# A change to a kernel

A Trainium2 kernel in raw Bass for eight cores. Each change is traced through the code before it is run; then its result is given, and at the end why.

## The inputs

From the reference program:

~~~python
D_MODEL = 1024
BATCH = 1
SEQ = 1024
DEPTH = 2
GRID_W = 64
CTX_LEN = 256
CONV_WIDTH = 512
CONV_K = 3
N_HEADS = 8
N_KV_HEADS = 2
GROUP = N_HEADS // N_KV_HEADS
HEAD_DIM = 64
ATTN_WIDTH = N_HEADS * HEAD_DIM
KV_WIDTH = N_KV_HEADS * HEAD_DIM
WINDOW = 128
BLOCK = 128
ROPE_THETA = 10000.0
ROPE_FREQS = HEAD_DIM // 4
EPS = 1e-6
NEG = -1e30
IN_COLS = 4 * CONV_WIDTH + 2 * ATTN_WIDTH + 2 * KV_WIDTH + 2 * D_MODEL
kernel_name = "hybrid_conv_swa_dit_block"
_drawn_inputs = setup_inputs
def setup_inputs(seed: int = 0) -> dict:
    key = jax.random.key(seed)
    ks = jax.random.split(key, 14)
    nrm = jax.random.normal
    f32 = jnp.float32
    return {
        "x": nrm(ks[0], (BATCH, SEQ, D_MODEL), f32),
        "c": nrm(ks[1], (BATCH, D_MODEL), f32),
        "ctx": nrm(ks[2], (BATCH, CTX_LEN, D_MODEL), f32),
        "c_ctx": nrm(ks[3], (D_MODEL,), f32),
        "norm_w": 1.0 + 0.02 * nrm(ks[4], (DEPTH, D_MODEL), f32),
        "w_mod": nrm(ks[5], (DEPTH, D_MODEL, 3 * D_MODEL), f32) * (0.5 * D_MODEL ** -0.5),
        "b_mod": 0.01 * nrm(ks[6], (DEPTH, 3 * D_MODEL), f32),
        "w_in": nrm(ks[7], (DEPTH, D_MODEL, IN_COLS), f32) * D_MODEL ** -0.5,
        "conv_w": nrm(ks[8], (DEPTH, CONV_K, CONV_WIDTH), f32) * CONV_K ** -0.5,
        "w_a_out": nrm(ks[9], (DEPTH, CONV_WIDTH, D_MODEL), f32) * CONV_WIDTH ** -0.5,
        "w_b_out": nrm(ks[10], (DEPTH, ATTN_WIDTH, D_MODEL), f32) * ATTN_WIDTH ** -0.5,
        "attn_sink": 0.5 * nrm(ks[11], (DEPTH, N_HEADS), f32),
        "w_o": nrm(ks[12], (DEPTH, D_MODEL, D_MODEL), f32) * D_MODEL ** -0.5,
        "final_norm_w": 1.0 + 0.02 * nrm(ks[13], (D_MODEL,), f32),
    }
def setup_inputs(seed=0):
    import zlib
    import numpy as np
    out = dict(_drawn_inputs(seed))
    spreads = {}
    factors = {'ctx': 5.613, 'norm_w': 7.302, 'b_mod': 6.476, 'attn_sink': 8.0, 'final_norm_w': 2.742}
    for name, (base, spread) in spreads.items():
        noise = np.random.default_rng([zlib.crc32(name.encode()), seed]).standard_normal(out[name].shape)
        drawn = base * np.exp(spread * noise) if base else spread * noise
        out[name] = __import__('jax').numpy.asarray(drawn.astype(out[name].dtype))
    for name, factor in factors.items():
        out[name] = (out[name] * factor).astype(out[name].dtype)
    return out
~~~

## The kernel

This version passes the check below. Parts that the changes do not touch are left out, as marked.

~~~python
import concourse.bass as bass
import numpy as np
from concourse import mybir
from contextlib import ExitStack
F32 = mybir.dt.float32
F32R = mybir.dt.float32r
BF16 = mybir.dt.bfloat16
ACT = mybir.ActivationFunctionType
ALU = mybir.AluOpType
AX = mybir.AxisListType
CORES = 8
D, SEQ, CTX, DEPTH, GRID_W = 1024, 1024, 256, 2, 64
CONV, CONV_K, HEADS, KV_HEADS, HD = 512, 3, 8, 2, 64
ATT, BLK, EPS, NEG = HEADS * HD, 128, 1e-6, -1e30
SCALE = HD ** -0.5
P = 128
KT = D // P
CT = CONV // P
PAIRS = HEADS // 2
BANK = 512
# ... lines 21 to 27 left out
WIN = 5 * BLK
LAT = 3 * BLK
MAIN = LAT + 2
OUTER = WIN - MAIN
HALF = OUTER // 2
STORE = MAIN + CTX
MIX = LAT + CTX
KEYS = WIN + CTX
# ... lines 36 to 40 left out
V_CW = V_BM + DEPTH * 3 * KT
V_FN = V_CW + DEPTH * CONV_K * CT
# ... lines 43 to 45 left out
GATES, LATE = KT // 2, 3 * KT
V_ALL = V_SEL + 4 * GATES
RAW = 4
WS = 3
# ... lines 50 to 58 stand in the diff
LAST_LATE = 2
FREE_MID = 3
M_ORDER = [(d, n) for d in range(KT - 2) for n in range(2)] + [(d, n) for n in range(2) for d in (KT - 2, KT - 1)]
class Part:
# ... lines 63 to 68 stand in the diff
        self.kind, self.layer, self.i, self.split = kind, layer, i, split
        self.parts = []
# ... lines 71 to 80 left out
        self.n, self.tiles, self.group = n, tiles, group
# ... lines 82 to 90 left out
    def early(self):
        return self.n < KT
# ... lines 93 to 96 left out
        self.n, self.layer, self.pair, self.block = n, layer, pair, block
        lat = block < CTX_BLK
        self.keys = ([block - 1, block, block + 1] if lat else []) + [CTX_BLK, CTX_BLK + 1]
# ... lines 100 to 105 left out
        self.part = Part(2 * BLK)
class Plan:
# ... lines 108 to 112 left out
    def new_tile(self, kind, layer, i, split=False):
# ... lines 114 to 116 left out
    def pair(self, layer, a, b, size=1):
        if not self.groups or len(self.groups[-1].pairs) == self.groups[-1].size:
            self.groups.append(Group(len(self.groups), size))
        tiles = [self.new_tile("mod", layer, a), self.new_tile("mod", layer, b)]
# ... lines 121 to 124 left out
        t = self.new_tile(kind, layer, i, layer == 0 or kind in "vk")
        lead = False
        if kind in "vk":
# ... lines 128 to 131 left out
        elif kind in ("wa", "wb"):
# ... lines 133 to 136 left out
        elif kind in ("C", "U"):
# ... lines 138 to 140 left out
        t.parts = [Part(*span) for span in spans]
# ... lines 142 to 149 left out
    def build(self):
        it = self.items
        due = []
        for layer in range(DEPTH):
# ... lines 154 to 192 left out
            def queries(pair):
                slots = self.tile("q", layer, pair)
                return slots, [("stack", slots[0][1], n) for n in range(len(slots))]
            if layer == 0:
                k, v = self.tile("k", 0, 0), self.tile("v", 0, 0)
# ... lines 198 to 219 stand in the diff
                it += [("stack", keys, 2), ("vturn", 0)] + stacks
                fill(3)
# ... lines 222 to 270 left out
                    self.late.append(self.new_tile("mod", 1, j))
# ... lines 272 to 291 left out
    def place_late(self):
        it = self.items
        first = it.index(("silu",)) + 1
# ... lines 295 to 304 left out
        for j, (t, s) in enumerate(passes):
            t.passes.append(j)
# ... lines 307 to 312 stand in the diff
        self.raw_before = {}
        for n, item in enumerate(self.items):
# ... lines 315 to 327 left out
            if item[0] == "slot":
                item[1].ends = n
                if item[1].begins is None:
# ... lines 331 to 336 stand in the diff
                    part.s, part.bank, part.off, with_.frees = with_.s, with_.bank, with_.w, False
                elif item[0] == "slot" and (item[1].layer, item[1].kind, item[1].i) == (0, "q", 0):
                    part.s, part.bank, slots = slots, BANKS + item[2], slots + 1
                else:
                    part.s, part.bank, part.turn = slots, ring % BANKS, ring // BANKS
# ... lines 342 to 348 stand in the diff
                if t.kind == "wo":
                    part.square, squares = squares, squares + 1
# ... lines 351 to 353 left out
                if t.kind in ("Z", "zb"):
# ... lines 355 to 361 stand in the diff
                part = self.find("wo", 0, KT - 1).parts[item[2]]
# ... lines 363 to 366 left out
        self.split = [t for t in self.tiles if t.split]
# ... lines 368 to 370 left out
        at = {}
# ... lines 372 to 383 stand in the diff
                after, low = placed[t.u]
# ... lines 385 to 399 left out
        early = {t.raw for group in self.groups if group.early() for t in group.tiles()}
# ... lines 401 to 431 left out
    def last(self, kind, layer, i=None, n=-1):
        return [t for t in self.tiles if t.kind == kind and t.layer == layer
                and i in (None, t.i)][-1].parts[n]
    def find(self, kind, layer, i):
        return next(t for t in self.tiles if (t.kind, t.layer, t.i) == (kind, layer, i))
def norm_parts(layer):
    if layer == 0:
        return [("x", 0, MAIN, 0), ("x", MAIN, CTX, MAIN), ("o", 0, OUTER, STORE)]
    return [("x", 1, LAT, 1), ("x", MAIN, CTX, MAIN)]
# ... lines 441 to 446 left out
def build(nc, plan, xa_in, vec_in, sil_in, cos_in, sin_in, mask_in, wt, out):
    stack = ExitStack()
    with stack:
        def sb(name, shape, dt=F32):
            return stack.enter_context(nc.sbuf_tensor(name, shape, dt))
# ... lines 452 to 459 left out
        ident, ident_b, ones = sb("ident", [P, P]), sb("ident_b", [P, P], BF16), sb("ones", [P, P])
        mask = sb("mask", [P, 6, BLK], BF16)
        cos_s, sin_s = sb("cos_s", [P, WIN]), sb("sin_s", [P, WIN])
        eps = sb("eps", [P, 1])
        vec = sb("vec", [P, V_ALL])
        silu_t, silu_p = sb("silu_t", [P, 2 * KT]), sb("silu_p", [P, KT, SHIFTS + ROWS])
# ... lines 466 to 471 stand in the diff
            sb(n, [P, 2, 2]) for n in ("mx", "negm", "sinkin", "sinkexp", "rsum", "rden"))
# ... lines 473 to 479 stand in the diff
        mid, kS, v_all, silu_b = (z6[n] for n in ("mid", "kS", "v_all", "silu_b"))
        z5 = zone([("early", [P, EARLY, KT * P], F32)], [("fourth", [P, 2, KT * P], F32R)],
                  [("szb", [P, PAIRS, MIX], F32)])
        early, fourth, szb = z5["early"], z5["fourth"], z5["szb"]
# ... lines 484 to 504 left out
        yS, xa, yf, h_own, x_own = (z1[n] for n in ("yS", "xa", "yf", "h_own", "x_own"))
        vraw, k_raw, k_shuf, k_out, m = (z1[n] for n in ("vraw", "k_raw", "k_shuf", "k_out", "m"))
        hO, mask_f, prob, pt, q_st, tanh_b, x1 = (
            z3[n] for n in ("hO", "mask_f", "prob", "pt", "q_st", "tanh_b", "x1"))
        acc, sq, hf = (z4[n] for n in ("acc", "sq", "hf"))
        cbs, cus, cvs, ths = ([z4[n], z1[n + "1"]] for n in ("cb", "cu", "cv", "th"))
        pp = stack.enter_context(nc.psum_tensor("pp", [P, BANKS, BANK], F32))
        pS = stack.enter_context(nc.psum_tensor("pS", [P, 3 * BANK], F32))
        pM = stack.enter_context(nc.psum_tensor("pM", [P, BANK], F32))
        def sem(name):
            return stack.enter_context(nc.semaphore(name))
        def sems(name, n):
            return [sem(f"{name}{i}") for i in range(n)]
        const_ready, vec_got, tab_got, silu_tanh, silu_ready, mask_ready, nsink_ready, half_bias = (
            sem(n) for n in ("const_ready", "vec_got", "tab_got", "silu_tanh", "silu_ready",
                             "mask_ready", "nsink_ready", "half_bias"))
        silu_got, late_tanh, late_silu, late_sum = (
            sem(n) for n in ("silu_got", "late_tanh", "late_silu", "late_sum"))
        x_got = sems("x_got", XCHUNKS)
# ... lines 524 to 526 left out
        slot_read = sems("slot_read", BANKS + 2)
        row_done, rows_kept, mod_done, modv_ready, moda_ready, modg_ready, own_t, own_ready = (
            sem(n) for n in ("row_done", "rows_kept", "mod_done", "modv_ready", "moda_ready", "modg_ready",
                             "own_t", "own_ready"))
        sq_ready, sqv_ready, sq_used, sq_added, sum_done, rms_ready, rstd_ready, spread_done, acc_ready = (
            sem(n) for n in ("sq_ready", "sqv_ready", "sq_used", "sq_added", "sum_done", "rms_ready", "rstd_ready",
# ... lines 533 to 538 stand in the diff
        v_turned, v_hi, v_lo = sem("v_turned"), sem("v_hi"), sem("v_lo")
        scores_done, mx_ready, negm_ready, sinkin_ready, exp_done, den_ready, rden_ready, p_ready = (
            sem(n) for n in ("scores_done", "mx_ready", "negm_ready", "sinkin_ready", "exp_done",
# ... lines 542 to 544 left out
        tanh_done, pads_zero, conv_step, y_hi, y_lo = (
            sem(n) for n in ("tanh_done", "pads_zero", "conv_step", "y_hi", "y_lo"))
# ... lines 547 to 550 left out
        def wait(eng, s, value):
            if value > 0:
                eng.wait_ge(s, value)
        def wait_summed(eng, part):
            eng.wait_ge(mm_done, part.s + 1)
        def wait_read(eng, part):
# ... lines 557 to 564 stand in the diff
            else:
                eng.wait_ge(kv_ready, part.kv + 1)
# ... lines 567 to 585 left out
            return 2 * i
# ... lines 587 to 607 stand in the diff
        def raw_tile(t):
# ... lines 609 to 649 left out
        def rope_places(t, part):
            if t.kind == "k":
                at = part.pos - CTX if part.src == "o" else part.pos
                places = [(k_raw, part.pos), (k_shuf, at), (k_out, at)]
            else:
                places = [(tensor, part.pos) for tensor in (q_raw, q_shuf, q_out)]
            if part.rope is None:
                places = places[:1]
            return [tensor[:, at:at + part.w] for tensor, at in places]
# ... lines 659 to 670 left out
        def key_cols(t, part):
            if part.src == "o":
                return [(0, 0, HALF), (HALF, HALF + MAIN, HALF)]
            if part.col == MAIN:
                return [(0, WIN, CTX)]
            return [(0, HALF + part.col, part.w)]
# ... lines 677 to 685 left out
        def _(sp):
            def load(t):
# ... lines 688 to 690 left out
                elif t.slot >= RAW + MORE + EARLY and plan.after_attention(t, before):
                    wait_summed(sp, x_av[0])
                    if t.slot >= RAW + MORE + EARLY + FREE_MID:
                        sp.wait_ge(late_sum, plan.passes)
                elif before:
# ... lines 696 to 706 stand in the diff
                    sp.dma_start(mask_f[:], mask_in).then_inc(tab_got, 16)
            for h in range(2):
                sp.wait_ge(out_ready, h + 1)
# ... lines 710 to 713 left out
        def _(pool):
            for t, value in ((silu_p, 0.0), (ident, 0.0), (ident_b, 0.0), (ones, 1.0), (eps, EPS)):
                pool.memset(t[:], value).then_inc(const_ready, 1)
            pool.wait_ge(const_ready, 3)
            for mat in (ident, ident_b):
# ... lines 719 to 724 stand in the diff
                for t in plan.split_after.get(n, []):
                    if t.ws_before() is not None:
                        wait_used(act, plan.split[t.ws_before()])
                    wait_raw(act, t)
                    act.activation(halves(t, 0), raw_tile(t), ACT.Copy).then_inc(w_hi, 1)
            def wait_roped(t, part):
# ... lines 731 to 737 stand in the diff
                    act.wait_ge(scores_done, steps_before(1, 0))
# ... lines 739 to 747 left out
            def stack_q(t, part):
                wait_roped(t, part)
# ... lines 750 to 756 stand in the diff
                act.activation(q_st[HD:P, 1, cols], r[HD:P], ACT.Copy).then_inc(st_hi, 1)
# ... lines 758 to 768 left out
            for at, item in enumerate(plan.items):
                kind = item[0]
                if kind == "silu":
                    act.wait_ge(silu_got, 16)
                    act.activation(tanh_b[:], silu_b[:], ACT.Tanh, scale=0.5).then_inc(late_tanh, 1)
                    act.wait_ge(late_silu, 1)
# ... lines 775 to 781 stand in the diff
                    wait(act, sq_used, k - 2)
                    act.activation(to, xa[:, k, :], ACT.Square).then_inc(sq_ready, 1)
                elif kind == "stat":
                    layer, n = item[1:]
# ... lines 786 to 798 stand in the diff
                elif kind == "own":
                    for k in range(KT):
                        act.wait_ge(own_t, k + 1)
                        act.activation(h_own[:, k, :], h_own[:, k, :], ACT.Identity,
                                       bias=modv[:, 1, k, 0:1]).then_inc(own_ready, 1)
# ... lines 804 to 809 left out
                elif kind == "modk":
# ... lines 811 to 813 left out
                    act.activation(modv[:, 0, k, :], pM[:, 4 * k:4 * k + 2], ACT.Identity,
# ... lines 815 to 829 stand in the diff
                    wait_summed(act, plan.find("wo", 0, KT - 1).parts[part])
                    if (part, k0) == (1, 0):
                        wait_read(act, plan.find("wo", 0, KT - 1).parts[0])
                        act.activation(x_own[:], x1[:, :, OWN:OWN + BLK], ACT.Copy).then_inc(x_kept, 1)
                    _, col, w, _ = norm_parts(layer)[part]
# ... lines 835 to 839 left out
                elif kind == "shift":
                    act.wait_ge(modv_ready, list(plan.mods_before).index(("modv", 1, 0, 3 * KT)) + 1)
                    wait_summed(act, plan.find("wo", 0, KT - 1).parts[0])
                    for s, col in enumerate((0, MAIN - 1)):
                        last = act.activation(hS[:, 0, :, col], modv[:, 1, 0:KT, s], ACT.Copy)
                    last.then_inc(shift_hi, 1)
# ... lines 846 to 852 stand in the diff
                        act.activation(to, to, ACT.Identity, bias=kv_bias[:, part.kv:part.kv + 1])\
# ... lines 854 to 974 left out
        def _(dve):
# ... lines 976 to 982 stand in the diff
                dve.tensor_tensor(shuf, shuf, sin_s[:, rope_cols(t, part)], ALU.mult).then_inc(rope_sin, 1)
                dve.wait_ge(rope_cos, part.rope + 1)
                dve.wait_ge(rope_sin, part.rope + 1)
                dve.tensor_tensor(after, after, shuf, ALU.add).then_inc(rope_out, 1)
# ... lines 987 to 1008 left out
            def low(t):
                dve.wait_ge(w_hi, t.u + 1)
                dve.tensor_tensor(halves(t, 1), raw_tile(t), halves(t, 0).bitcast(F32), ALU.subtract)\
                    .then_inc(w_lo[t.ws()], 1)
# ... lines 1013 to 1015 left out
            def scaled(layer, part, k, to):
                name, col, w, a = norm_parts(layer)[part]
                s = 1 if col == MAIN else 0
                dve.scalar_tensor_tensor(out=to[:, 0:w],
                                         in0=x1[:, k, col:col + w] if layer else xa[:, k, a:a + w],
                                         scalar=mod_a[:, layer, k, s:s + 1], in1=acc[:, a:a + w],
                                         op0=ALU.mult, op1=ALU.mult).then_inc(xn_ready, 1)
# ... lines 1023 to 1030 left out
            def lowered(layer, part, k, h):
                name, col, w, _ = norm_parts(layer)[part]
                s = 1 if col == MAIN else 0
                to = hS if name == "x" else hO
                dve.wait_ge(hh_ready, norm_before(layer, part, k) + 1)
                dve.scalar_tensor_tensor(out=to[:, 1, k, col:col + w], in0=h[:, 0:w],
                                         scalar=modv[:, layer, k, s:s + 1],
                                         in1=to[:, 0, k, col:col + w].bitcast(F32),
                                         op0=ALU.add, op1=ALU.subtract).then_inc(hl_ready, 1)
# ... lines 1040 to 1083 left out
            for at, item in enumerate(plan.items):
# ... lines 1085 to 1101 left out
                elif kind == "square" and item[1] == KT - 1:
                    k = item[1]
                    dve.wait_ge(x_got[k // XK], 16)
# ... lines 1105 to 1134 stand in the diff
                    group = list(plan.mods_before).index(item) + 1
                    if layer:
# ... lines 1137 to 1193 left out
                elif kind == "rope":
                    rope(item[1], item[1].parts[item[2]])
                elif kind == "slot":
# ... lines 1197 to 1203 stand in the diff
                        dve.tensor_tensor(kv_place(t, part), src(part), acc[:, part.col:part.col + part.w], ALU.mult)\
                            .then_inc(kv_scaled, 1)
# ... lines 1206 to 1356 left out
        def _(pe):
            def open_part(part):
# ... lines 1359 to 1365 stand in the diff
                elif t.kind == "q" and layer and t.i == 0:
# ... lines 1367 to 1423 left out
            for item in plan.items:
                kind = item[0]
                if kind == "row":
                    pair, group = item[1], item[1].group
# ... lines 1428 to 1433 stand in the diff
                        for k in range(KT):
                            g = k % GROUPS
# ... lines 1436 to 1441 left out
                elif kind == "modsum":
                    group = item[1]
                    tiles = group.tiles()
                    pe.wait_ge(rows_kept, group.n + 1)
                    wait(pe, modv_ready, group.sum_after)
                    at = 4 * group.n if group.early() else 2 * (tiles[0].layer * 3 * KT + tiles[0].i)
                    pe.matmul(pM[:, at:at + 2 * len(tiles)], rows_s[:], vec[:, V_SEL:V_SEL + 2 * len(tiles)],
# ... lines 1449 to 1491 stand in the diff
                    wait_added(pe, 0, KT - 1, n)
# ... lines 1493 to 1497 left out
                        project(*item[1:])
# ... lines 1499 to 1505 stand in the diff
                        for n, b in enumerate(blocks[4 * r:4 * r + 4]):
                            at = r * BANK + n * BLK
# ... lines 1508 to 1562 left out
    tokens = np.concatenate([np.arange(HALF, HALF + MAIN), np.arange(HALF), np.arange(HALF + MAIN, WIN)])
# ... lines 1564 to 1592 left out
    plan = Plan()
# ... lines 1594 to 1600 left out
        kind, layer, i = t.kind, t.layer, t.i
        if kind in ("wa", "wb"):
# ... lines 1603 to 1616 left out
    for core in range(CORES):
        win = padded[core * BLK:core * BLK + WIN]
        tokens = np.concatenate([win[HALF:HALF + MAIN], ctx[0], win[:HALF], win[HALF + MAIN:]])
# ... lines 1620 to 1630 left out
~~~

## The check

Each version is built for the chip and then run in the instruction-level simulator with its race detector on. The run must end, and the outputs must be finite and agree with the reference within bounds. A version can fail by a data race, a semaphore race, a deadlock, NaN or inf, wrong values, a read of memory that it has not written, or a refusal by the build. The simulator fills memory that was never written with NaN and refuses most reads of bytes that still belong to an earlier tile. The race detector takes semaphore waits and drains, with what follows from them, as order. Queue order serves between TensorE's matmuls and transposes, except in the row-tile case below; on another engine it does not order a compute instruction's write after an earlier compute instruction's read, whatever the distance. It also counts as data races, when nothing orders them, two engines on one PSUM bank and 32-partition quadrant, reads included; two matmuls from different row tiles of one tiling mode into one bank and quadrant; and two Pool instructions in which different Q7 cores both read or both write the same 16 partitions, the cores being counted from each operand's start partition. A wait on an engine's compute instruction covers its earlier compute instructions. Most reads of SBUF or PSUM bytes last written under another tensor's name are refused, padding included.

## Change 1, to the kernel above

~~~diff
--- before.py
+++ after.py
@@ -50,9 +50,13 @@
 MORE = 2 * WS
 BANKS = 4
 EARLY = 2
-XCHUNKS = 4
+XCHUNKS = KT
 XK = KT // XCHUNKS
 GROUPS, ROWS = 4, 32
+SQ_POOL = (1, 3, 5)
+X_AFTER = {("k", 0): (0,), ("mod", 1): (1, 2), ("mod", 2): (3,), ("mod", 3): (4, 5), ("mod", 4): (6, 7)}
+FIRSTS = 8
+SPREAD_K = 6
 SHIFTS = 4 * GATES - 2
 CHUNK = KEYS // GROUPS
 MID = 5
@@ -63,6 +67,7 @@
     def __init__(self, w, src=None, col=None, pos=None):
         self.w, self.src, self.col, self.pos = w, src, col, pos
         self.rope = self.stack = self.kv = None
+        self.pre, self.first = 0, None
         self.off, self.frees, self.turn, self.lead, self.n = 0, True, 0, 0, w
 class Tile:
     def __init__(self, kind, layer, i, split):
@@ -198,22 +203,27 @@
                 slots, stacks = queries(0)
                 keys = k[0][1]
                 early = [self.pair(0, j, KT + j) for j in range(KT)]
-                def rows_at(j):
-                    return [("row", early[j])] if j < KT else []
+                def rows(j):
+                    return [("row", early[j])]
                 def summed(j):
-                    return [("modsum", early[j].group), ("modk", j), ("norm0", j)] if j < KT else []
-                def first(kind, j):
-                    return [("first", kind, j)]
-                it += [("square", j) for j in range(KT)]
-                it += [("stat", 0, 0), ("rstd", 0, 0), ("table",)] + rows_at(0) + [("spread",)] + summed(0)
-                it += first("k", 0) + rows_at(1) + summed(1) + rows_at(2) + first("k", 1) + summed(2)
-                it += first("v", 0) + first("v", 1) + rows_at(3) + first("k", 2) + summed(3) + first("v", 2)
-                it += first("q", 0) + rows_at(4) + first("q", 1) + summed(4) + first("k", 3) + first("q", 2)
-                it += first("v", 3) + rows_at(5) + first("q", 3)
-                for j in range(4, KT):
-                    it += summed(j + 1) + first("k", j)
-                    it += first("v", j) + rows_at(j + 2) + first("q", j) if j < KT - 1 else first("q", j) + first("v", j)
-                it += k + slots + v + [("stack", keys, 0)]
+                    return [("modsum", early[j].group), ("modk", j), ("pre", j)]
+                def first(kinds, j):
+                    return [("first", kind, j) for kind in kinds]
+                def square(*js):
+                    return [("square", j) for j in js]
+                def norms(*js):
+                    return [("norm0", j) for j in js]
+                it += rows(0) + summed(0) + square(0) + first("kv", 0)
+                it += rows(1) + summed(1) + square(1) + first("kv", 1) + square(2) + first("q", 0) + first("q", 1)
+                it += rows(2) + summed(2) + first("kv", 2) + square(3) + first("q", 2)
+                it += rows(3) + summed(3) + first("k", 3) + square(4) + first("v", 3) + square(5) + first("q", 3)
+                it += rows(4) + summed(4) + first("k", 4) + square(6) + first("v", 4) + square(7) + first("q", 4)
+                it += [("stat", 0, 0), ("rstd", 0, 0), ("table",)] + rows(5) + summed(5) + first("k", 5)
+                it += [("spread", 0)] + first("v", 5) + [("spread", 1)] + first("q", 5) + rows(6) + summed(6) + norms(0)
+                it += first("k", 6) + rows(7) + first("v", 6) + summed(7) + norms(1, 2) + first("q", 6)
+                it += first("k", 7) + norms(3, 4) + first("vq", 7) + norms(5, 6)
+                it += norms(7) + k + slots + v + [("pads",)]
+                it += [("frope", t, n) for t, n in ((keys, 0), (keys, 2), (slots[0][1], 0))] + [("stack", keys, 0)]
                 fill(1)
                 it.append(("stack", keys, 1))
                 fill(1)
@@ -307,6 +317,7 @@
         self.passes = len(passes)
     def number(self):
         squares = adds = kvs = 0
+        firsts = 0
         slots = ring = ropes = stacks = splits = tanhs = 0
         self.mods_before = {}
         self.th_tiles = []
@@ -331,6 +342,9 @@
                     item[1].begins = n
             if item[0] in ("slot", "av"):
                 part = item[1].part if item[0] == "av" else item[1].parts[item[2]]
+                if item[0] == "slot" and item[1].layer == 0 and (item[1].kind in "vk" or (item[1].kind, item[1].i) == ("q", 0)):
+                    part.first, firsts = firsts, firsts + 1
+                    part.pre = (3 if item[1].kind == "q" else 2) if item[2] == 0 else 0
                 shared = item[0] == "slot" and item[1].layer == 0 and item[1].kind in "vk"
                 if shared and item[2] == 2:
                     with_ = item[1].parts[1]
@@ -342,7 +356,7 @@
                     slots, ring = slots + 1, ring + 1
             if item[0] == "slot":
                 t, part = item[1], item[1].parts[item[2]]
-                if t.kind in "kq" and (part.src == "o" or part.col != MAIN) and part.lead == 0:
+                if t.kind in "kq" and (part.src == "o" or part.col != MAIN) and part.lead == 0 and part.first is None:
                     part.rope, ropes = ropes, ropes + 1
                 if t.layer and t.kind in "vk":
                     part.kv, kvs = kvs, kvs + 1
@@ -355,7 +369,7 @@
                     part.tanh, tanhs = tanhs, tanhs + 1
                     if item[2] == 0:
                         self.th_tiles.append(t)
-            if item[0] == "rope":
+            if item[0] in ("rope", "frope"):
                 part = item[1].parts[item[2]]
                 part.rope, ropes = ropes, ropes + 1
             if item[0] == "added" and item[1] == 0:
@@ -372,12 +386,12 @@
         for n, item in enumerate(self.items):
             if item[0] == "modsum":
                 at["modsum", item[1].n] = n
-            elif item[0] in ("modk", "norm0"):
+            elif item[0] in ("modk", "pre"):
                 at[item] = n
             elif item[0] == "stack" and item[1].layer == 0 and item[1].i == 0:
                 at["stack", item[1].kind, item[2]] = n
-        placed = [(at["modk", 0], None), (at["norm0", 1], at["norm0", 1]), (at["norm0", 2], at["norm0", 2]),
-                  (at["norm0", 6], at["norm0", 6]), (at["stack", "k", 0], at["stack", "k", 0]),
+        placed = [(at["modk", 0], None), (at["pre", 0], at["pre", 0]), (at["pre", 1], at["pre", 1]),
+                  (at["pre", 6], at["pre", 6]), (at["stack", "k", 0], at["stack", "k", 0]),
                   (at["stack", "k", 2], at["stack", "k", 2]), (at["stack", "q", 1], at["stack", "q", 1])]
         for t in self.split:
             if t.u < len(placed):
@@ -466,6 +480,7 @@
         rows_s = sb("rows_s", [P, P])
         late_s = sb("late_s", [P, LATE, 2])
         kv_bias = sb("kv_bias", [P, 4])
+        f_bias, f_last = sb("f_bias", [P, 6]), sb("f_last", [P, FIRSTS])
         modv, mod_a = sb("modv", [P, DEPTH, 3 * KT, 2]), sb("mod_a", [P, DEPTH, KT, 2])
         nsink, nw_b = sb("nsink", [P, DEPTH * HEADS]), sb("nw_b", [P, 2, KT])
         mx, negm, sinkin, sinkexp, rsum, rden = (
@@ -473,7 +488,7 @@
         raw = sb("raw", [P, RAW, KT * P])
         z0 = zone([("more", [P, MORE, KT * P], F32)], [("ws", [P, WS, 2, KT * P], F32R)])
         more, ws = z0["more"], z0["ws"]
-        hS = sb("hS", [P, 2, KT, STORE], F32R)
+        hS = sb("hS", [P, 2, KT, STORE + 2], F32R)
         z6 = zone([("mid", [P, MID, KT * P], F32)],
                   [("mid_", [P, FREE_MID, KT * P], F32), ("silu_b", [P, 2 * D], F32)],
                   [("kS", [P, 2, KV_HEADS, KEYS], F32R), ("v_all", [P, KEYS // BLK, KV_HEADS, P], F32R)])
@@ -533,6 +548,8 @@
                              "spread_done", "acc_ready"))
         rest_ready, shift_hi, shift_lo, kv_scaled, kv_ready = (
             sem(n) for n in ("rest_ready", "shift_hi", "shift_lo", "kv_scaled", "kv_ready"))
+        s0_hi, s0_lo, ph_ready, pl_ready, blk_done, f_scaled, f_ready, sqp_ready = (
+            sem(n) for n in ("s0_hi", "s0_lo", "ph_ready", "pl_ready", "blk_done", "f_scaled", "f_ready", "sqp_ready"))
         xn_ready, hh_ready, hl_ready = (sem(n) for n in ("xn_ready", "hh_ready", "hl_ready"))
         rope_cos, rope_shuf, rope_sin, rope_out, st_hi, st_lo = (
             sem(n) for n in ("rope_cos", "rope_shuf", "rope_sin", "rope_out", "st_hi", "st_lo"))
@@ -557,8 +574,33 @@
             eng.wait_ge(slot_read[part.bank], part.turn + 1)
         def src(part):
             if part.bank >= BANKS:
-                return pS[:, (part.bank - BANKS) * BANK:(part.bank - BANKS) * BANK + part.w]
-            return pp[:, part.bank, part.off + part.lead:part.off + part.lead + part.w]
+                at = (part.bank - BANKS) * BANK + part.pre
+                return pS[:, at:at + part.w]
+            at = part.off + part.lead + part.pre
+            return pp[:, part.bank, at:at + part.w]
+        def first_bank(part):
+            bank = pS[:, (part.bank - BANKS) * BANK:(part.bank - BANKS + 1) * BANK] if part.bank >= BANKS \
+                else pp[:, part.bank, :]
+            if part.src == "o":
+                return bank[:, part.off:part.off + OUTER], hO, slice(0, OUTER)
+            if part.col == MAIN:
+                return bank[:, 0:CTX], hS, slice(MAIN + 2, MAIN + 2 + CTX)
+            return bank[:, 0:MAIN + 2], hS, slice(0, MAIN + 2)
+        def first_places(t, part):
+            if t.kind == "v":
+                return [(vraw[:, b:b + w], a, w) for a, b, w in key_cols(t, part)]
+            return [(rope_places(t, part)[0], 0, part.w)]
+        def first_bias(t, part):
+            at = 2 * "kqv".index(t.kind) + (1 if part.col == MAIN else 0)
+            return f_bias[:, at:at + 1]
+        def wait_taken(eng, part):
+            if part.first is None:
+                wait_kv(eng, part)
+            else:
+                eng.wait_ge(f_ready, part.first + 1)
+        def pre_parts(k):
+            return [(hS, slice(2, 2 + MAIN), slice(0, MAIN), 0), (hS, slice(2 + MAIN, 2 + STORE), slice(MAIN, STORE), 1),
+                    (hO, slice(0, OUTER), slice(STORE, KEYS), 0)]
         def wait_kv(eng, part):
             if part.kv is None:
                 wait_read(eng, part)
@@ -587,21 +629,23 @@
         YB = 2 * CT
         def m_before(layer, d, n):
             return M_ORDER.index((d, n)) if layer == 0 else 2 * KT + d
-        SQUARES = KT - 1
+        SQUARES = KT - 1 - len(SQ_POOL)
         def sq_before(layer, j, n):
             return SQUARES + plan.find("wo", layer, j).parts[n].square
         def wait_added(eng, layer, j, n):
             eng.wait_ge(sq_added, plan.find("wo", layer, j).parts[n].added + 1)
         def norm_before(layer, part, k):
-            return 3 * k + part if layer == 0 else 3 * KT + part * KT + k
+            return 2 * k + part if layer == 0 else 2 * KT + part * KT + k
         def h_of(part):
             return hO if part.src == "o" else hS
         def squares(k):
             return acc[:] if k % 3 == 2 else sq[:, k % 3]
         def grouped():
             return sq[:, 1, CHUNK:2 * CHUNK]
+        def spread_to(g):
+            return pM[:, 2 * P:2 * P + CHUNK] if g % 2 else pS[:, 2 * BANK:2 * BANK + CHUNK]
         def rows_of(group):
-            return pS[:, 2 * BANK:2 * BANK + P] if group.early() else pM[:, P:2 * P]
+            return pM[:, P:2 * P]
         STATS = {0: 1, 1: 2, 2: 1}
         def stat_before(layer):
             return sum(STATS[n] for n in range(layer))
@@ -696,11 +740,11 @@
                     wait_raw_free(sp, before)
                 sp.dma_start(raw_tile(t), wt[t.raw]).then_inc(raw_got[t.slot], 16)
             sp.dma_start(vec[:], vec_in).then_inc(vec_got, 16)
-            for n in range(XCHUNKS):
-                k = slice(n * XK, (n + 1) * XK)
-                sp.dma_start(xa[:, k], xa_in[:, k]).then_inc(x_got[n], 16)
             for t in plan.tiles:
                 load(t)
+                if t.layer == 0 and (t.kind == "k" or t.kind == "mod" and KT <= t.i < 2 * KT):
+                    for k in X_AFTER.get((t.kind, t.i % KT), ()):
+                        sp.dma_start(xa[:, k], xa_in[:, k]).then_inc(x_got[k], 16)
                 if t.raw == plan.tables_after:
                     sp.dma_start(cos_s[:], cos_in).then_inc(tab_got, 16)
                     sp.dma_start(sin_s[:], sin_in).then_inc(tab_got, 16)
@@ -719,6 +763,10 @@
                 pool.affine_select(out=mat[:], in_=mat[:], compare_op=ALU.not_equal, fill=1.0,
                                    base=0, pattern=[[-1, P]], channel_multiplier=1)\
                     .then_inc(const_ready, 1)
+            for k in SQ_POOL:
+                pool.wait_ge(x_got[k], 16)
+                wait(pool, sq_used, k - 2)
+                pool.tensor_tensor(squares(k), xa[:, k, :], xa[:, k, :], ALU.mult).then_inc(sqp_ready, 1)
         @block.scalar
         def _(act):
             def split_after(n):
@@ -731,7 +779,7 @@
                 if part.rope is not None:
                     act.wait_ge(rope_out, part.rope + 1)
                 else:
-                    wait_kv(act, part)
+                    wait_taken(act, part)
             def stack_k(t, part):
                 wait_roped(t, part)
                 if t.layer:
@@ -750,7 +798,7 @@
                 wait(act, scores_done, steps_before(t.layer, 0 if t.layer else t.i))
                 if t.layer:
                     act.wait_ge(x_kept, 1)
-                    act.wait_ge(hl_ready, 5 * KT)
+                    act.wait_ge(hl_ready, 4 * KT)
                 cols = mix(part)
                 r = roped(t, part)
                 act.activation(q_st[0:HD, 0, cols], r[0:HD], ACT.Copy)
@@ -775,7 +823,7 @@
                     act.dma_start(x1[:], xa_in[:, :, 0:STORE]).then_inc(x1_got, 16)
                 elif kind == "square":
                     k = item[1]
-                    if k == KT - 1:
+                    if k == KT - 1 or k in SQ_POOL:
                         continue
                     act.wait_ge(x_got[k // XK], 16)
                     to = squares(k)
@@ -786,13 +834,13 @@
                     a, w = stat_parts(1)[n] if layer else (0, CHUNK)
                     act.wait_ge(const_ready, 7)
                     act.wait_ge(sum_done, stat_before(layer) + n + 1)
-                    act.activation(acc[:, a:a + w] if layer else grouped(), pS[:, n * BANK:n * BANK + w], ACT.Sqrt,
+                    bank = n if layer else 2
+                    act.activation(acc[:, a:a + w] if layer else grouped(), pS[:, bank * BANK:bank * BANK + w], ACT.Sqrt,
                                    bias=eps[:, 0:1], scale=1.0 / D).then_inc(rms_ready, 1)
                 elif kind == "spread":
-                    for h in range(2):
-                        act.wait_ge(spread_done, h + 1)
-                        act.activation(acc[:, 2 * h * CHUNK:2 * (h + 1) * CHUNK].rearrange("p (g t) -> p g t", g=2),
-                                       pp[:, 2 * h:2 * h + 2, 0:CHUNK], ACT.Copy, scale=1.0 / ROWS)\
+                    for g in (2 * item[1], 2 * item[1] + 1):
+                        act.wait_ge(spread_done, g + 1)
+                        act.activation(acc[:, g * CHUNK:(g + 1) * CHUNK], spread_to(g), ACT.Copy, scale=1.0 / ROWS)\
                             .then_inc(acc_ready, 1)
                 elif kind == "table":
                     act.preload_act_table(ACT.Exp)
@@ -815,15 +863,25 @@
                                    bias=vec[:, V_BM + k:V_BM + k + 1], scale=0.5)
                     act.activation(mod_a[:, 0, k, :], pM[:, 4 * k + 2:4 * k + 4], ACT.Identity,
                                    bias=nw_b[:, 1, k:k + 1], scale=nw_b[:, 0, k:k + 1]).then_inc(modv_ready, 1)
+                elif kind == "pre":
+                    k = item[1]
+                    act.wait_ge(modv_ready, k + 1)
+                    act.wait_ge(x_got[k], 16)
+                    act.activation(hS[:, 0, k, 0:2], modv[:, 0, k, :], ACT.Copy).then_inc(s0_hi, 1)
+                    for to, cols, tokens, s in pre_parts(k):
+                        act.activation(to[:, 0, k, cols], xa[:, k, tokens], ACT.Copy, scale=mod_a[:, 0, k, s:s + 1])\
+                            .then_inc(ph_ready, 1)
                 elif kind == "norm0":
                     k = item[1]
-                    act.wait_ge(modv_ready, k + 1)
-                    for part in range(3):
-                        name, col, w, _ = norm_parts(0)[part]
-                        s = 1 if col == MAIN else 0
+                    if k < KT - 1:
+                        act.wait_ge(blk_done, k + 1)
+                    else:
+                        wait_summed(act, plan.find("q", 0, 0).parts[-1])
+                    for part in range(2):
+                        _, col, w, _ = norm_parts(0)[part]
                         act.wait_ge(xn_ready, norm_before(0, part, k) + 1)
-                        act.activation((hS if name == "x" else hO)[:, 0, k, col:col + w], hf[:, part, 0:w],
-                                       ACT.Identity, bias=modv[:, 0, k, s:s + 1]).then_inc(hh_ready, 1)
+                        act.activation(hS[:, 0, k, col:col + w], hf[:, (2 * k + part) % 4, 0:w], ACT.Identity,
+                                       bias=modv[:, 0, k, part:part + 1]).then_inc(hh_ready, 1)
                 elif kind == "norm":
                     layer, part, k0, k1 = item[1:]
                     act.wait_ge(moda_ready, 1)
@@ -846,7 +904,12 @@
                 elif kind == "slot":
                     t, n = item[1:]
                     part, layer = t.parts[n], t.layer
-                    if part.kv is not None:
+                    if part.first is not None:
+                        act.wait_ge(f_scaled, part.first + 1)
+                        for to, _, _ in first_places(t, part):
+                            last = act.activation(to, to, ACT.Identity, bias=first_bias(t, part))
+                        last.then_inc(f_ready, 1)
+                    elif part.kv is not None:
                         act.wait_ge(kv_scaled, part.kv + 1)
                         wait_read(act, part)
                         to = kv_place(t, part)
@@ -976,7 +1039,7 @@
             def rope(t, part):
                 before, shuf, after = rope_places(t, part)
                 dve.wait_ge(tab_got, 48)
-                wait_kv(dve, part)
+                wait_taken(dve, part)
                 dve.tensor_tensor(after, before, cos_s[:, rope_cols(t, part)], ALU.mult).then_inc(rope_cos, 1)
                 dve.stream_shuffle(shuf, before, list(range(16, 32)) + list(range(16))).then_inc(rope_shuf, 1)
                 dve.wait_ge(rope_shuf, part.rope + 1)
@@ -1105,30 +1168,38 @@
                     to = squares(k)
                     dve.wait_ge(sq_used, k - 2)
                     dve.tensor_tensor(to, xa[:, k, :], xa[:, k, :], ALU.mult).then_inc(sqv_ready, 1)
+                elif kind == "pre":
+                    k = item[1]
+                    if k == 0:
+                        low(plan.split[0])
+                    dve.wait_ge(s0_hi, k + 1)
+                    dve.tensor_tensor(hS[:, 1, k, 0:2], modv[:, 0, k, :], hS[:, 0, k, 0:2].bitcast(F32), ALU.subtract)\
+                        .then_inc(s0_lo, 1)
+                    for n, (to, cols, tokens, s) in enumerate(pre_parts(k)):
+                        dve.wait_ge(ph_ready, 3 * k + n + 1)
+                        dve.scalar_tensor_tensor(out=to[:, 1, k, cols], in0=xa[:, k, tokens],
+                                                 scalar=mod_a[:, 0, k, s:s + 1], in1=to[:, 0, k, cols].bitcast(F32),
+                                                 op0=ALU.mult, op1=ALU.subtract).then_inc(pl_ready, 1)
                 elif kind == "norm0":
                     k = item[1]
-                    dve.wait_ge(modv_ready, k + 1)
+                    dve.wait_ge(acc_ready, GROUPS)
                     for part in range(2):
-                        dve.wait_ge(acc_ready, part + 1)
-                        if k:
-                            dve.wait_ge(hl_ready, norm_before(0, part, k - 1) + 1)
-                        scaled(0, part, k, hf[:, part])
-                        if k == part == 0:
-                            low(plan.split[0])
-                    lowered(0, 0, k, hf[:, 0])
-                    if k:
-                        dve.wait_ge(hl_ready, norm_before(0, 2, k - 1) + 1)
-                    scaled(0, 2, k, hf[:, 2])
-                    for part in (1, 2):
-                        lowered(0, part, k, hf[:, part])
-                    if k == KT - 1:
-                        dve.wait_ge(hl_ready, 3 * KT)
-                        dve.memset(cus[0][:, MAIN:MAIN + 1], 0.0)
-                        dve.memset(ths[0][:, LAT:MAIN], 0.0)
-                        dve.memset(cus[0][:, STORE + 1:STORE + 2], 0.0).then_inc(pads_zero, 1)
-                        dve.wait_ge(pads_zero, 1)
-                        dve.wait_ge(tab_got, 48)
-                        dve.tensor_copy(mask[:], mask_f[:]).then_inc(mask_ready, 1)
+                        if k > 1:
+                            dve.wait_ge(hl_ready, norm_before(0, part, k - 2) + 1)
+                        scaled(0, part, k, hf[:, (2 * k + part) % 4])
+                    for part in range(2):
+                        lowered(0, part, k, hf[:, (2 * k + part) % 4])
+                elif kind == "pads":
+                    dve.wait_ge(hl_ready, 2 * KT)
+                    dve.wait_ge(f_scaled, FIRSTS)
+                    dve.memset(cus[0][:, MAIN:MAIN + 1], 0.0)
+                    dve.memset(ths[0][:, LAT:MAIN], 0.0)
+                    dve.memset(cus[0][:, STORE + 1:STORE + 2], 0.0).then_inc(pads_zero, 1)
+                    dve.wait_ge(pads_zero, 1)
+                    dve.wait_ge(tab_got, 48)
+                    dve.tensor_copy(mask[:], mask_f[:]).then_inc(mask_ready, 1)
+                elif kind == "frope":
+                    rope(item[1], item[1].parts[item[2]])
                 elif kind == "modv":
                     layer, t0, t1 = item[1:]
                     first = layer * 3 * KT + t0
@@ -1197,7 +1268,18 @@
                     t, n = item[1:]
                     part, layer = t.parts[n], t.layer
                     cb, cu, cv, th = (bufs[layer] for bufs in (cbs, cus, cvs, ths))
-                    if part.kv is not None:
+                    if part.first is not None:
+                        wait_summed(dve, part)
+                        if n == 0:
+                            at = 2 * "kqv".index(t.kind)
+                            dve.tensor_copy(f_bias[:, at:at + 2], first_bank(part)[0][:, 0:2])
+                        base = STORE if part.src == "o" else part.col
+                        for to, a, w in first_places(t, part):
+                            last = dve.tensor_tensor(to, src(part)[:, a:a + w], acc[:, base + a:base + a + w], ALU.mult)
+                        last.then_inc(f_scaled, 1)
+                        if part.frees:
+                            dve.tensor_copy(f_last[:, part.first:part.first + 1], first_bank(part)[0][:, 0:1]).then_inc(slot_read[part.bank], 1)
+                    elif part.kv is not None:
                         wait_summed(dve, part)
                         dve.wait_ge(rstd_ready, stat_before(1) + 1 + n)
                         dve.wait_ge(rest_ready, 1)
@@ -1359,7 +1441,9 @@
                 wait(pe, slot_read[part.bank], part.turn)
             def wait_tokens(t, n, k):
                 layer = t.layer
-                if t.kind == "v":
+                if layer == 0 and (t.kind, t.i) == ("C", 0):
+                    pe.wait_ge(hl_ready, norm_before(0, n, k) + 1)
+                elif t.kind == "v":
                     pe.wait_ge(hl_ready, norm_before(layer, n, k) + 1)
                     if layer:
                         pe.wait_ge(shift_lo, 1)
@@ -1428,6 +1512,8 @@
                     wait(pe, rows_kept, group.n)
                     if not group.early():
                         wait(pe, modv_ready, pair.rows_after)
+                    if group.n == SPREAD_K:
+                        pe.wait_ge(acc_ready, GROUPS)
                     for e, t in enumerate(pair.tiles):
                         wait_raw(pe, t)
                         at = SHIFTS - 2 * (pair.place + e)
@@ -1449,43 +1535,51 @@
                               start=True, stop=True).then_inc(mod_done, 1)
                     if group.n == 0:
                         for n in range(3):
-                            pe.matmul(pS[:, BANK:BANK + LAT], ones[:], xa[:, n, 0:LAT], start=True, stop=True)
+                            pe.matmul(pS[:, BANK:BANK + P], ones[:], ones[:], start=True, stop=True)
                 elif kind == "square":
                     k = item[1]
                     if k == KT - 1:
                         pe.wait_ge(sqv_ready, 1)
+                    elif k in SQ_POOL:
+                        pe.wait_ge(sqp_ready, SQ_POOL.index(k) + 1)
                     else:
-                        pe.wait_ge(sq_ready, k + 1)
+                        pe.wait_ge(sq_ready, k + 1 - sum(1 for other in SQ_POOL if other < k))
+                    if k == 0:
+                        pe.wait_ge(const_ready, 7)
                     for g in range(GROUPS):
-                        last = pe.matmul(pS[g * ROWS:(g + 1) * ROWS, 0:CHUNK], ones[:, 0:ROWS],
-                                         squares(k)[:, g * CHUNK:(g + 1) * CHUNK], start=(k == 0), stop=(k == KT - 1))
+                        last = pe.matmul(pS[g * ROWS:(g + 1) * ROWS, 2 * BANK:2 * BANK + CHUNK], ones[:, 0:ROWS],
+                                         squares(k)[:, g * CHUNK:(g + 1) * CHUNK], start=(k == 0), stop=(k == KT - 1),
+                                         skip_group_check=True)
                     last.then_inc(sum_done if k == KT - 1 else sq_used, 1)
                 elif kind == "spread":
                     pe.wait_ge(rstd_ready, 1)
-                    for g in range(GROUPS):
+                    for g in (2 * item[1], 2 * item[1] + 1):
                         rows = slice(g * ROWS, (g + 1) * ROWS)
-                        last = pe.matmul(pp[:, g, 0:CHUNK], ones[rows, :], grouped()[rows, :], start=True, stop=True)
-                        if g % 2:
-                            last.then_inc(spread_done, 1)
+                        if item[1]:
+                            pe.wait_ge(acc_ready, g - 1)
+                        pe.matmul(spread_to(g), ones[rows, :], grouped()[rows, :], start=True, stop=True)\
+                            .then_inc(spread_done, 1)
                 elif kind == "first":
                     kind, k = item[1:]
                     t = plan.find(kind, 0, 0)
                     if k == 0:
-                        pe.wait_ge(acc_ready, 2)
                         pe.wait_ge(w_hi, t.u + 1)
                     for n, part in enumerate(t.parts):
-                        pe.wait_ge(hh_ready, norm_before(0, n, k) + 1)
-                        o = src(part)
-                        a, c = h_of(part), slice(part.col, part.col + part.w)
+                        pe.wait_ge(ph_ready, 3 * k + n + 1)
+                        o, a, c = first_bank(part)
                         hi, lo = (halves(t, x)[:, k * P:(k + 1) * P] for x in range(2))
                         pe.matmul(o, hi, a[:, 0, k, c], start=(k == 0 and n < 2), stop=False, skip_group_check=True)
                         if k == n == 0:
                             wait_split(pe, t)
                         pe.matmul(o, lo, a[:, 0, k, c], start=False, stop=False, skip_group_check=True)
-                        pe.wait_ge(hl_ready, norm_before(0, n, k) + 1)
+                        pe.wait_ge(pl_ready, 3 * k + n + 1)
+                        if n == 0:
+                            pe.wait_ge(s0_lo, k + 1)
                         last = pe.matmul(o, hi, a[:, 1, k, c], start=False, stop=(k == KT - 1), skip_group_check=True)
                         if k == KT - 1 and part.frees:
                             last.then_inc(mm_done, 1)
+                    if kind == "q" and k < KT - 1:
+                        last.then_inc(blk_done, 1)
                 elif kind == "stat" and item[1]:
                     layer, n = item[1:]
                     a, w = stat_parts(layer)[n]
@@ -1499,7 +1593,7 @@
                 elif kind == "vturn":
                     layer = item[1]
                     for part in plan.find("v", layer, 0).parts + plan.find("q", layer, 0).parts:
-                        wait_kv(pe, part)
+                        wait_taken(pe, part)
                     pe.wait_ge(rms_ready, stat_before(layer + 1))
                     blocks = v_blocks(layer)
                     for r in range(V_ROUNDS[layer]):
~~~

### Trace

1. Hunks in order.
- Constants: XCHUNKS=8, XK=1, SQ_POOL, X_AFTER, SPREAD_K=6. Part gains `pre` and `first`.
- Item order: rows, squares, "first" blocks and "pre" interleave. The norms come late, then `k + slots + v`, pads and frope.
- number(): `first` and `pre` are set, and rope numbers move. The split places use "pre".
- Buffers: f_bias, f_last, and hS widened by 2 columns. New semaphores are s0_*, ph/pl_ready, blk_done, f_scaled, f_ready and sqp_ready.
- Helpers: src offset, first_bank, wait_taken; spread_to uses pS bank 2 and pM; rows_of is always pM.
- Engines: SP x loads, Pool squares, ACT pre/norm0/spread/slot, DVE pre/norm0/pads/slot, PE rows, squares, spread and first.

2. Shapes. WIN=640, LAT=384, MAIN=386, OUTER=254, STORE=642, KEYS=896, CHUNK=224. first_bank takes 388, 256 and 254 columns. Parts 1 and 2 share a bank: 256+254=510, within 512. For k, pre=2 and width 386 ends at 388; for q, pre=3 and width 384 ends at 387. The hS slices 0:388 and 388:644 fit STORE+2=644.

3. Banks. The ring gives k pp banks 0,1 and v banks 2,3; q takes pS banks 0,1. Part 2 issues without start, onto bits that part 1's start=True cleared over that bank; its columns are disjoint, so it overwrites first and then adds, as the Trainium skill's PSUM page describes. The warm-up writes pS bank 1 before q's first start, on the same engine. Fine.

4. Squares. The buffer is k%3 with a wait for `sq_used` k-2, so k=3 needs square 0 consumed. ACT does 0,2,4,6, and PE waits sq_ready 1,2,3,4. Pool does 1,3,5 with sqp_ready 1,2,3. DVE does 7 after x_got[7] and sq_used 5. The four row groups write separate quadrants of pS bank 2, each started at k=0. Nothing else uses bank 2 until the spread. This closes. Pool's inputs and output are all SBUF fp32, which is legal.

5. Is `ones` ready for the warm-up, which now runs before the `const_ready` 7 wait in square 0? PE lines 1367 to 1423 are left out and may hold a wait; the printed lines do not decide it.

6. Can PE write pM while ACT reads it? Rows(1) follows first k 0, which waits `ph_ready` 1. That comes from ACT "pre" 0, after modk 0's pM reads. Rows(6) likewise follows first k 5. The spread into pM at g=1 follows first k 5 (ph_ready 16 to 18), so modk 5 is past. g=2 waits acc_ready 1 and g=3 waits acc_ready 2. Rows(6) waits `acc_ready` 4. The bank is guarded in each case.

7. "pre". ACT gives ph_ready three counts per k, and PE waits 3k+n+1 for the high part. DVE gives pl_ready on the same numbering, and PE waits it before the low part. s0_lo is waited at n=0, and s0_hi precedes it through DVE. k=0: 1,2,3; k=4: 13,14,15; k=7: 22,23,24. This agrees.

8. norm0 must overwrite hS[:, :, k] only after k, v and q have read it as raw tokens. For k<7 ACT waits `blk_done` k+1, raised on q's last matmul of block k. In each block q is issued after k and v: block 0 has kv then q, block 5 has k, v, q, and block 6 has k, v, q. The matmuls finish in order, so this covers all three.

9. For k=7 ACT waits `wait_summed(act, plan.find("q", 0, 0).parts[-1])`, which is mm_done >= part.s+1. Which matmul meets that count? The items are `norms(7) + k + slots + v`, and number() counts in item order. k part 0 has s=0. k part 1 has s=1, which part 2 shares by `part.s ... = with_.s`. q takes s=2 and 3. v takes s=4 and 5.

10. The increments come from PE's "first" at k=7: `if k == KT - 1 and part.frees: last.then_inc(mm_done, 1)`. Block 7 is issued as `first("k", 7) + norms(3, 4) + first("vq", 7)`, and first() walks its string, so the order is k, v, q. k raises mm_done to 1 and 2, v raises it to 3 and 4, and q raises it only to 5 and 6. The removed code issued `first("q", j) + first("v", j)` at j=7, which matched the numbering; the new order does not.

11. Consequence on ACT. norm0(7) waits mm_done 4, which is v's end. It then writes hS[:, 0, 7, ...] by Identity, while PE's q matmuls of block 7 read `a[:, 0, k, c]` of the same columns. Does another wait order them? xn_ready comes from DVE, which waited acc_ready and hl_ready, neither tied to q at k=7. blk_done stops at q6. Nothing closes it. DVE's `lowered` writes hS[:, 1, 7] after hh_ready and meets the same matmuls.

12. Consequence on DVE. Slot q part 0 waits mm_done 3, which is v part 0's last matmul, and part 1 waits 4. It then runs `dve.tensor_copy(f_bias...)` from pS bank 0 and multiplies `src(part)`, while PE may still be accumulating block 7 into that bank. This is a PSUM read against PE writes on one bank and quadrant. Slot v waits 5 and 6, later than needed, so it is safe but comes after the q reads.

13. Could an earlier DVE wait cover q7? The k slots wait mm_done 1 and 2, and hl_ready goes back only to ACT's mm_done 4. No chain reaches q's block 7.

14. hf ring: slots (2k+part)%4 wait hl_ready of k-2, whose low pass reads hf after ACT did. Closed. The spread's outputs into acc follow rstd, after square 5's use of acc was consumed. Closed.

15. Deadlock: of PE, norm0(7) needs only counts that PE reaches without it, and PE's block 7 waits on "pre", not on norms. No cycle appears in the printed lines.

16. Ranking: the mm_done numbering fault holds on every schedule, as missing order. The first access is ACT's or DVE's hS write at k=7 against q's reads, then DVE's pS read. Values could also come out wrong, but the forecast is that the detector reports a data race first.

Verdict before the run: it fails with a data race (chance of passing: 4 in 100).

### Result

The version failed with a data race.

~~~text
RaceCondition: Single-core race (core 0)
WRITE(hS) without proper synchronization with prior op READ(hS) which is PE instruction #363, but this WRITE is only synchronized with PE instructions through #361.
Prior Instruction I-4392 :  PE Matmult out=[dt.float32@pS_set:[[1536, 128], [1, 388]]] in=[dt.float32r@hS_set+4508:[[10304, 128], [1, 388]], dt.float32r@ws_set+6016:[[6144, 128], [1, 128]]] start_tensor_calc=False stop_tensor_calc=False tile_size=(128, 128) tile_position=(0, 0) 
Current Instruction I-580 : ACT Activation out=[dt.float32r@hS_set+4508:[[10304, 128], [1, 386]]] in=[dt.float32@hf_set+772:[[1544, 128], [1, 386]], dt.float32@modv_set+14:[[96, 128], [1, 1]], 1, 0] func=ActivationFunctionType.Identity  update:S[hh_ready]++1
~~~

## Trying a fix

Steps 9 to 11 found this. PE #363 is q's block-7 low product into pS bank 0. ACT's `norm0` write at hS offset 4508 = 7*644 is covered only through #361, v's last product: it waited mm_done 4. Numbering q after v makes that wait 6 and also mends step 12's slot waits.

~~~diff
--- before.py
+++ after.py
@@ -223,5 +223,5 @@
                 it += first("k", 6) + rows(7) + first("v", 6) + summed(7) + norms(1, 2) + first("q", 6)
                 it += first("k", 7) + norms(3, 4) + first("vq", 7) + norms(5, 6)
-                it += norms(7) + k + slots + v + [("pads",)]
+                it += norms(7) + k + v + slots + [("pads",)]
                 it += [("frope", t, n) for t, n in ((keys, 0), (keys, 2), (slots[0][1], 0))] + [("stack", keys, 0)]
                 fill(1)
~~~

Slots now number k 0 and 1, v 2 and 3, q 4 and 5, the order in which PE raises mm_done. ACT's norm0(7) waits 6, after k, v and q have read block 7, and DVE's slots wait for their own sums. Banks do not move, since q's are fixed and v keeps its ring places; `first` stays consistent. The remaining risk is a second fault in left-out users of the slot order, or one that this race hid. Chance of passing: 77 in 100.

The patched version failed with a data race.

~~~text
PsumBankConflict: PSUM bank conflict (core 0): PE WRITE(pS) and the earlier DVE READ(pS) both use PSUM bank 5, partitions 0-31, and nothing orders them: the earlier instruction is DVE instruction #92 and engine PE is only synchronized with DVE instructions through #91. Two engines may not access one 2048-byte PSUM bank within the same 32-partition quadrant at the same time, reads included and whether or not their bytes overlap (here partitions 0-127 on DVE and 0-127 on PE): the bank is one single-ported RAM per partition and the hardware does not arbitrate. On trn2 the NEFF runs to completion and NRT reports TRAINIUM_NC_ERROR_TYPE_PSUM_COLLISION (NRT_EXEC_COMPLETED_WITH_ERR, code 1004), a colliding read can return corrupted data and a colliding Activation or DVE write is mostly dropped; measured for every pairing of a PE write, an Activation read or write and a DVE read or write in one block, clean across quadrants and across banks. Order the two with a semaphore wait, or put them on different banks. (neuron-cc's scheduler fences such pairs, in a pass concourse does not run; Tile ser
~~~

### A second try, on top of the first

The first fault no longer shows; the new order exposed a second one. With four banks in `pp`, bank 5 is `pS` bank 1, the bank of q's context part. Its slot reads that bank with the multiply that raises f_scaled, then again with the `f_last` copy that raises slot_read. `vturn`, likely the PE writer in its second round, takes `wait_taken`, which follows f_ready back to f_scaled only: DVE #91 covered, copy #92 not. While v's slots came after q's, their f_scaled counts covered that copy; now q's second slot is the last. The change set this off by waiting on f_ready where the replaced `wait_kv` of these parts waited for slot_read. PE needs slot_read of q's banks before it reuses `pS`. Ring banks already get that wait in `open_part`, so `vturn` is the place.

~~~diff
--- before.py
+++ after.py
@@ -1595,4 +1595,6 @@
                     for part in plan.find("v", layer, 0).parts + plan.find("q", layer, 0).parts:
                         wait_taken(pe, part)
+                        if part.first is not None and part.bank >= BANKS:
+                            wait_read(pe, part)
                     pe.wait_ge(rms_ready, stat_before(layer + 1))
                     blocks = v_blocks(layer)
~~~

Both q parts have turn 0 and raise slot_read of their own bank once in DVE's slots, so PE waits for 1 on each, after the `f_last` copies. Those copies need only mm_done 5 and 6, raised long before `vturn`, so no cycle arises. Layer 1 is untouched, its `first` being None. The risk left is that bank 5's writer is another left-out PE item ahead of `vturn`, or a third fault behind this one. Chance of passing: 82 in 100.

The patched version passed the check.

The run confirms that both races are gone in the simulator; the patched version was not run on a chip. The reorder cures the numbering fault, and the `slot_read` wait cures the bank fault; the reorder was run alone and met the bank fault, and the wait was not run without the reorder. The change's interleaving stays; v's slots are now handled before q's. The second try's naming of `vturn` as the writer rested on left-out lines; the pass shows that the colliding write comes after the added wait, and the printed lines do not show which item issues it.

## Why change 1 failed

The rule comes from the code: `part.s` is numbered in item order and `wait_summed` waits `mm_done >= part.s + 1`, while PE raises the count in issue order. The two orders must agree. Before the change they did: the items ended `k + slots + v`, and block 7 issued `first("q", j) + first("v", j)`.

The second race has its own rule: a wait on a DVE instruction covers that one and earlier ones, not a later one. `f_ready` follows from `f_scaled`, but the `f_last` copy comes after it. Before the change, `vturn` waited for `slot_read` of q's banks. In the failing version v's later slots covered the copy; the first patch put q's last, so the added `wait_read` has to supply it.

A chip could be harmed by the first fault: the Trainium skill's architecture page calls unsynchronised access to shared memory by independent engines a real hazard, and q could multiply overwritten tokens. For the second, its PSUM page says that a read colliding with a PE write on one bank and quadrant raises an error and can return wrong data.

The trace in hindsight. The forecast was right and so was the cause. Step 10 decided it, with step 11 naming the reported pair.

Step 4 has one false statement: "Nothing else uses bank 2 until the spread". ACT's "stat" item reads `pS[:, bank * BANK:bank * BANK + w]` with bank 2 before the spread. It waits `sum_done`, and the spread waits `rstd_ready`; the lines that raise `rstd_ready` are left out, but the patched version, with this part unchanged, passed without a race there.

Step 5 rested on left-out lines. The patched version, with that part unchanged, shows no race there in the simulator.

Step 12's second fault, DVE reading q's bank at counts 3 and 4, was not named by the message. In the patched version q's slots wait for 5 and 6, which q itself raises, so it is gone.

The trace did not ask what covers the `f_last` copies when `vturn` reuses q's banks. In the version traced, v's later slots did so through item order alone.

To carry over. When a change reorders the matmul groups that raise a shared counting semaphore, compare their issue order with the order in which the waits were numbered. Also check that the wait guarding an overwrite names the last group that reads those bytes. Before reordering the items as a repair, look for a trailing read that only a later item's count had covered.
